# A change to a kernel

A Trainium2 kernel in raw Bass. Each change is traced through the code before it is run; then its result is given, and at the end why.

## The inputs

From the reference program:

~~~python
D_MODEL = 1024
BATCH = 1
SEQ = 256
DEPTH = 2
MOBA_HEADS = 8
HEAD_DIM = 64
MOBA_BLOCK = 256
MOBA_TOPK = 3
MOBA_Q_CHUNK = 16
MLA_HEADS = 8
MLA_Q_LORA = 384
MLA_KV_LORA = 256
MLA_NOPE = 64
MLA_ROPE = 32
MLA_V = 64
ROPE_THETA = 10000.0
DIFF_HEADS = 4
DIFF_QK = 64
DIFF_V = 2 * DIFF_QK
PLE_DIM = 256
Q_BLOCK = 128
NORM_EPS = 1e-5
NEG = -1e30
MOBA_W = MOBA_HEADS * HEAD_DIM
MLA_W = MLA_HEADS * MLA_V
DIFF_W = DIFF_HEADS * DIFF_V
DIFF_QK_W = DIFF_HEADS * 2 * DIFF_QK
IN_SIZES = (MOBA_W, MOBA_W, MOBA_W, MOBA_W,
            MLA_Q_LORA, MLA_KV_LORA, MLA_ROPE, MLA_W,
            DIFF_QK_W, DIFF_QK_W, DIFF_W, DIFF_W)
IN_WIDTH = sum(IN_SIZES)
N_BRANCH = 3
ALPHA = (2 * DEPTH) ** 0.25
BETA = (8 * DEPTH) ** -0.25
D_MIX = D_MODEL
GROUP_DIM = 64
W_A = D_MIX // 4
W_SSD = D_MIX // 2
W_CONF = D_MIX - W_A - W_SSD
A_CONV = 3
SSD_HEAD_DIM = 64
SSD_HEADS = W_SSD // SSD_HEAD_DIM
SSD_GROUPS = 2
SSD_STATE = 128
SSD_CONV = 4
SSD_CHUNK = 128
CONF_KERNEL = 31
def setup_inputs(seed=0):
    out = dict(first_inputs(seed))
    for name, value in second_inputs(seed + 1).items():
        if name != "x":
            out[name + "_2"] = value
    return out
def setup_inputs(seed=0):
    import zlib
    import numpy as np
    out = dict(_drawn_inputs(seed))
    spreads = {}
    factors = {'mla_q_norm_g': 8.0,
     'mla_kv_norm_g': 8.0,
     'diff_lambda': 2.862,
     'diff_subln_g': 8.0,
     'b_merge': 8.0,
     'conf_ln_g_2': 4.339,
     'conf_ln_b_2': 5.741,
     'norm_final_2': 8.107,
     'conv_ssd_b_2': 3.349,
     'ssd_norm_w_2': 3.432,
     'norm_ffn_2': 2.703}
    for name, (base, spread) in spreads.items():
        noise = np.random.default_rng([zlib.crc32(name.encode()), seed]).standard_normal(out[name].shape)
        drawn = base * np.exp(spread * noise) if base else spread * noise
        out[name] = __import__('jax').numpy.asarray(drawn.astype(out[name].dtype))
    for name, factor in factors.items():
        out[name] = (out[name] * factor).astype(out[name].dtype)
    return out
~~~

## The kernel

This version passes the check below. Parts that the changes do not touch are left out, as marked.

~~~python
from contextlib import ExitStack
import numpy as np
import concourse.bass as bass
from concourse import mybir
F32 = mybir.dt.float32
ACT = mybir.ActivationFunctionType
ALU = mybir.AluOpType
AX = mybir.AxisListType
P = 128
S = 256
TT = S // P
D = 1024
DT = D // P
LAYERS = 2
# ... lines 15 to 17 left out
MLA_D = HD + ROPE
# ... lines 19 to 29 left out
BANKS = 4
# ... lines 31 to 79 left out
    def at(self, turn, n):
        return turn * self.per + n
class Groups:
# ... lines 83 to 87 left out
    def index(self, name):
        return self.names.index(name)
# ... lines 90 to 93 left out
    def wait_full(self, eng, turn, name):
        eng.wait_ge(self.full.h, self.full.at(turn, self.index(name) + 1))
        return self.index(name) % BANKS
    def drained_by(self, name):
        return self.drained[self.owner[self.index(name)]].h
    def wait_drained(self, eng, turn, name):
        g = self.index(name)
        s = self.drained[self.owner[g]]
        eng.wait_ge(s.h, s.at(turn, self.nth(g)))
    def wait_bank(self, eng, turn, name):
        g = self.index(name)
        if g >= BANKS:
            self.wait_drained(eng, turn, self.names[g - BANKS])
# ... lines 107 to 155 left out
def build_kernel(nc, a, out):
    ctx = ExitStack()
    with ctx:
# ... lines 159 to 164 left out
        def signal(name, per=0):
            return Signal(sem(name), per)
        bank = [ctx.enter_context(nc.psum_tensor(f"bank{i}", [P, 512], F32)) for i in range(8)]
# ... lines 168 to 174 left out
        xT = sb("xT", [P, DT, S])
# ... lines 176 to 178 left out
        sq = sb("sq", [P, DT, S])
# ... lines 180 to 212 left out
        pleT, merged = aqk, dqk
        r1, ou = qb, kb
# ... lines 215 to 249 left out
        hh = sb_r("h_high", [P, DT, S], m3)
        hl = sb_r("h_low", [P, DT, S], m3)
        m3.close()
        htok = sb("htok", [P, TT, D], m2)
# ... lines 254 to 259 left out
        xgh = sb_r("gathered_high", [P, DT, P], m2)
        xgl = sb_r("gathered_low", [P, DT, P], m2)
# ... lines 262 to 274 left out
        h_part, hh_ready, hl_ready = (signal(n, 4) for n in ("h_tiles_ready", "h_high_ready", "h_low_ready"))
# ... lines 276 to 279 left out
        ones_set = sem("ones_set")
        x0_full, x0_taken = sem("x_transposed"), sem("x_taken")
        x_ready = signal("x_ready", DT)
# ... lines 283 to 285 left out
        dr_v = signal("drained_by_vector", sum(o == "v" for _, o in ORDER1))
        G1 = Groups([x for x in ORDER1 if x[0] not in STEPS], full, dr_a, dr_v)
# ... lines 288 to 297 left out
        halfb = signal("half_bias", 1)
        rope_q, kroped, kall = signal("q_roped", 4), signal("k_roped", 1), signal("k_rope_spread", 1)
        mgd = signal("merged", 8)
# ... lines 301 to 307 stand in the diff
        def slot_e(u):
            return (u + RING) % RING_E
        def expert_unit(u, cols, k):
            return ring_e[:, slot_e(u), 0:k * cols].rearrange("p (k n) -> p k n", n=cols)
        def views(b, n=2):
            return bank[b][:, :].rearrange("p (t s) -> p t s", t=n)
# ... lines 314 to 355 left out
        full2 = signal("group2_full", len(ORDER2))
        over_ready = signal("over_list_ready")
        @block.sync
        def _(sp):
            sp.dma_start(cst[:, :], a["cst"]).then_inc(cst_in, 16)
            sp.dma_start(sq[:, :, :].rearrange("p (t a) s -> p t (a s)", t=TT),
                         a["x"][0].rearrange("(t p) d -> p t d", p=P)).then_inc(x_in, 16)
            with sp.Fori(0, LAYERS) as layer:
                for u, (name, c0, cols, k) in enumerate(UNITS1):
                    s, n = slot_freed(KINDS1, u) if u >= RING else (w_free, u + 1)
                    sp.wait_ge(s.h, s.at(layer, n))
                    src = {"p": "p", "w_a": "w_branch_a", "w_b": "w_branch_b", "w_c": "w_branch_c",
                           "w_pg": "w_ple_gate", "w_uq": "mla_w_uq", "w_ukv": "mla_w_ukv"}.get(name, name)
                    dram = a[src][bass.ds(layer, 1), 0:k * P, c0:c0 + cols] if name != "p" else \
# ... lines 370 to 377 left out
            def at_step(first, n):
                return slice(first, first + n) if isinstance(first, int) else bass.ds(first, n)
# ... lines 380 to 420 left out
                             h[:, :, :].rearrange("p (t a) s -> p t (a s)", t=TT)[:, t, :]).then_inc(out_done, 16)
            sp.wait_ge(out_done, 16 * TT)
        d2a = signal("drained2_by_scalar", sum(o == "a" for _, o in ORDER2))
# ... lines 424 to 430 stand in the diff
        dtb_r = signal("dt_spread", 1)
        em_exp, em_r = signal("decay_exp", 4), signal("decay_cb", 4)
        cf_sum, cf_sq, cf_std, cf_half, cf_t, cf_done = (signal(n, 1) for n in (
# ... lines 434 to 436 left out
        x_up = signal("x_updated")
        pad0 = sem("pads_cleared")
        b1_end = (LAYERS + 1) * DT
# ... lines 440 to 453 left out
        nrm = {n: signal("final_" + n) for n in ("sq", "full", "eps", "std", "rstd", "h")}
        fin_full = signal("result_full")
        @block.tensor
        def _(pe):
# ... lines 458 to 464 left out
            def split_project(b, slot, lo_at, x, count, wait_x=None):
                wh, wl = (w[:, slot, :].rearrange("p (k n) -> p k n", n=S) for w in (whi, wlo))
                for t in range(2):
                    pe.wait_ge(lo_done.h, lo_at + t)
                    cols = slice(t * P, (t + 1) * P)
                    for kk in range(DT):
# ... lines 471 to 474 left out
                        ins = mm(views(b)[:, t, :], wl[:, kk, cols], x[0][:, kk, :], False, kk == DT - 1)
                    ins.then_inc((used if t == 0 else count).h, 1)
            def split_values(b, slot, lo_at, x, count):
                wh, wl = (w[:, slot, :].rearrange("p (k n) -> p k n", n=S) for w in (whi, wlo))
                pe.wait_ge(lo_done.h, lo_at + 1)
                for t in range(TT):
                    rows = slice(t * P, (t + 1) * P)
                    for kk in range(DT):
                        mm(views(b)[:, t, :], x[0][:, kk, rows], wh[:, kk, :], kk == 0, False)
                        mm(views(b)[:, t, :], x[1][:, kk, rows], wh[:, kk, :], False, False)
                        ins = mm(views(b)[:, t, :], x[0][:, kk, rows], wl[:, kk, :], False, kk == DT - 1)
# ... lines 486 to 488 left out
            xtok = sq[:, :, :].rearrange("p (t a) s -> p t (a s)", t=TT)
# ... lines 490 to 496 left out
            def layer_body(layer):
# ... lines 498 to 504 left out
                def take(cols, k):
                    u = turn_to("plain")
                    s = landed[u % RING]
                    pe.wait_ge(s.h, s.at(layer, 16 * (u // RING + 1)))
                    return unit_view(u % RING, cols, k)
                def take_split(name):
                    turn_to("split")
                    q = splits[0]
                    splits[0] += 1
                    assert SPLIT1[q] == name
# ... lines 515 to 524 stand in the diff
                def values(name, w, x, k):
                    b = begin(name)
                    for t in range(TT):
# ... lines 528 to 531 left out
                def scores(n):
# ... lines 533 to 536 left out
                    elif kind == "diff":
# ... lines 538 to 545 left out
                    def qk(m):
# ... lines 547 to 549 left out
                        part = slice(HD * (m % 2), HD * (m % 2) + HD)
# ... lines 551 to 586 left out
                def wait_x(pair):
                    pe.wait_ge(xl_ready.h, xl_ready.at(layer, pair + 1))
                for name, who in ORDER1:
# ... lines 590 to 625 left out
                    elif name[:2] == "pl":
                        j = int(name[2])
                        if j == 0:
                            w = take(1024, 2)
                            G1.wait_drained(pe, layer, "pt")
                        project(name, w[:, :, 256 * j:256 * j + 256], peT, 2)
                    elif name[:2] == "uq":
                        if name == "uq0":
                            pe.wait_ge(ms_done.h, ms_done.at(layer, 1))
                        project(name, take(192, 3), cn, 3, m=MLA_D)
                    elif name[:1] == "r":
                        if name == "rk":
                            G1.wait_drained(pe, layer, "mc2")
                            src, width = kr[0:MLA_D, :], S
                        else:
                            j = int(name[2])
                            G1.wait_drained(pe, layer, f"uq{j}")
                            src, width = qb[0:MLA_D, 2 * j:2 * j + 2, :], 2 * S
                        b = begin(name)
                        mm(bank[b][0:MLA_D, 0:width], cst[0:MLA_D, C_ROT:C_ROT + MLA_D], src,
                           True, True).then_inc(full.h, 1)
                    elif name[:2] == "kn":
                        j = int(name[2])
                        if j == 0:
                            w = take(1024, 2)
# ... lines 651 to 657 left out
                    elif name[:2] == "mv":
# ... lines 659 to 665 left out
                    elif name[:2] == "dn":
# ... lines 667 to 671 left out
                    elif name[:2] in ("ba", "bb", "bc"):
                        j, c = int(name[2]), "abc".index(name[1])
                        if j % 2 == 0:
                            w = take(512, 4)
                        if j == 0:
# ... lines 677 to 698 stand in the diff
                        split_project(begin(name), *take_split(name), wait_x if name == "aq0" else None)
                assert unit[0] == len(UNITS1)
            with pe.Fori(0, LAYERS) as layer:
# ... lines 702 to 713 left out
            def take(cols, k):
                u = turn_to("plain")
                unit_wait(pe, first_units + u)
                return unit_view(u % RING, cols, k)
            def take_split(count):
# ... lines 719 to 721 left out
                return q % 2, 2 * (first_splits + q) + 1, (hh, hl), count
            def wait_h(k):
                return lambda pair: pe.wait_ge(hl_ready.h, hl_ready.at(k, pair + 1))
            def mixer(m):
                def begin(name):
                    return G2.wait_bank(pe, m, name)
                def project(name, w, x, k=DT):
                    b = begin(name)
                    for t in range(2):
                        for kk in range(k):
# ... lines 732 to 747 stand in the diff
                        for t in range(TT):
                            for kk in range(DT):
                                ins = mm(bank[b][:, 8 * t:8 * t + 8], h[:, kk, t * P:(t + 1) * P],
                                         w[:, kk, :], kk == 0, kk == DT - 1)
                        ins.then_inc(full2.h, 1)
                    elif name == "acs":
# ... lines 754 to 758 left out
                        mm(bank[b][:, 8:16], cst[:, C_TRI:C_TRI + P], x[:, 1, :], False, True).then_inc(
                            full2.h, 1)
                    elif name[:3] == "acb":
# ... lines 762 to 769 left out
                        ins.then_inc(full2.h, 1)
                    elif name[:2] == "xt":
# ... lines 772 to 777 left out
                        ins.then_inc(full2.h, 1)
                    elif name[:2] == "cb":
# ... lines 780 to 784 left out
                        mm(bank[b][:, S:S + P], xc[:, 4 + g, P:S], xc[:, 6 + g, P:S], True, True).then_inc(full2.h, 1)
                    elif name in ("cm", "cv"):
# ... lines 787 to 789 left out
                        mean(name, gc if name == "cm" else sq, (0, 1) if name == "cm" else (4, 5), 0, KV_LORA).then_inc(full2.h, 1)
                    elif name[:2] == "ys":
                        j = int(name[2])
                        if j == 0:
                            G2.wait_drained(pe, m, "xt1")
                        pe.wait_ge(em_r.h, em_r.at(m, 2 * j + 2))
                        b = begin(name)
                        for hh in range(4 * j, 4 * j + 4):
                            dst = views(b)[HD * (hh % 2):HD * (hh % 2) + HD, (hh % 4) // 2, :]
                            mm(dst, xdt[:, 0, hh * HD:(hh + 1) * HD], em[:, hh, 0:S], True, False)
                            ins = mm(dst[:, P:S], xdt[:, 1, hh * HD:(hh + 1) * HD], em[:, hh, S:S + P], False, True)
                        ins.then_inc(full2.h, 1)
                    elif name == "gn":
                        pe.wait_ge(yz_sq.h, yz_sq.at(m, 1))
                        begin(name)
                        mean(name, sq, (0, 1), 0, KV_LORA)
                        mean(name, sq, (2, 3), 1, KV_LORA).then_inc(full2.h, 1)
                    elif name[:2] == "wo":
                        if name == "wo0":
                            G2.wait_drained(pe, m, "ab")
                            pe.wait_ge(yn_done.h, yn_done.at(m, 1))
                            pe.wait_ge(cf_done.h, cf_done.at(m, 1))
                        project(name, take(256, 8), cat)
# ... lines 813 to 820 stand in the diff
                    pe.wait_ge(nrm["h"].h, n - 1)
            def down(w, x):
                for kk in range(2):
                    for t in range(DT):
# ... lines 825 to 834 left out
            pe.wait_ge(hl_ready.h, hl_ready.at(1, 4))
            with pe.Fori(0, FD // 2) as jj:
                for u in range(6):
                    owed[0] = owed_by(ffn_at + u)
                    if u < 4:
                        q = len(SPLIT2) + u
                        split_project(u, q % 2, jj * 8 + (2 * (first_splits + q) + 1), (hh, hl), ff_full)
# ... lines 842 to 851 left out
            down(take(1024, 2), hf[:, 0]).then_inc(ff_down.h, 1)
            mixer(1)
            norm(2)
            w = take(8, 8)
            for t in range(TT):
                for kk in range(DT):
                    ins = mm(bank[1][:, 8 * t:8 * t + 8], h[:, kk, t * P:(t + 1) * P], w[:, kk, :],
                             kk == 0, kk == DT - 1)
# ... lines 860 to 973 left out
        def _(act):
            def fn(dst, src, func, **kw):
                return nc.scalar.activation(dst, src, func, **kw)
# ... lines 977 to 995 left out
            for b in range(4):
                act.wait_ge(x0_full, b + 1)
                copy(xT[:, 2 * b:2 * b + 2, :], views(b)).then_inc(x_ready.h, 2)
            def layer_body(layer):
                def drain(name, dst, scale=1.0, rows=slice(0, P)):
# ... lines 1001 to 1024 left out
                def gate_tanh(names, first):
                    for i, name in enumerate(names):
# ... lines 1027 to 1029 left out
                        fn(tmp[:, i, :], bank[b][:, :], ACT.Tanh, scale=0.5).then_inc(z_tanh.h, 1)
# ... lines 1031 to 1053 left out
                fn(lam[:, 0:2], lam[:, 0:2], ACT.Exp).then_inc(lame.h, 1)
# ... lines 1055 to 1069 left out
                for i, name in enumerate(("mc0", "mc1")):
                    b = G1.wait_full(act, layer, name)
                    copy(cq[:, 2 * i:2 * i + 2, :], views(b))
                    fn(gates[:, 2 * i:2 * i + 2, :], views(b), ACT.Square).then_inc(dr_a.h, 1)
# ... lines 1074 to 1077 left out
                fn(gates[:, 4, :], views(b)[:, 0, :], ACT.Square)
                copy(kr[HD:MLA_D, :], views(b)[HD:MLA_D, 1, :]).then_inc(dr_a.h, 1)
                G1.wait_drained(act, layer, "ms")
                fn(rstd[:, 0:2, :], rstd[:, 0:2, :], ACT.Sqrt).then_inc(ms_std.h, 1)
# ... lines 1082 to 1087 left out
                for j in range(4):
                    drain(f"uq{j}", qb[0:MLA_D, 2 * j:2 * j + 2, :], MLA_D ** -0.5, slice(0, MLA_D))
                for j in range(4):
                    drain(f"kn{j}", kb[0:HD, 2 * j:2 * j + 2, :], 1.0, slice(0, HD))
# ... lines 1092 to 1094 left out
                copy(kb[HD:MLA_D, :, :], kr[HD:MLA_D, :].unsqueeze(1).broadcast_to([ROPE, HEADS, S])).then_inc(
# ... lines 1096 to 1100 left out
                fn(gates[:, 0:4, :], y[:, 8:12, :], ACT.Square).then_inc(dn_sq.h, 1)
# ... lines 1102 to 1108 left out
                fn(rstd[:, :, :], rstd[:, :, :], ACT.Sqrt).then_inc(dn_std.h, 1)
# ... lines 1110 to 1121 left out
                for j in range(4):
                    b = G1.wait_full(act, layer, f"pg{j}")
                    if j >= 2:
                        act.wait_ge(r2_ready.h, r2_ready.at(layer, j - 1))
# ... lines 1126 to 1133 stand in the diff
                    act.wait_ge(normed.h, normed.at(layer, t + 1))
                    fn(xT[:, t, :], r1[:, t, :], ACT.Identity, bias=par[:, P_LB + t:P_LB + t + 1]).then_inc(
# ... lines 1136 to 1141 stand in the diff
            def after(m, name):
                i = m * (len(SPLIT2) + 2 * FD) + SPLIT2.index(name)
                def free(t):
                    if t == 0:
                        act.wait_ge(used.h, first_splits + i + 1)
                    else:
                        G2.wait_full(act, m, name)
                if i + 2 < len(split_at2):
                    split2(i + 2, free)
            def high_parts(k):
                for n in range(4):
# ... lines 1153 to 1163 stand in the diff
                b = G2.wait_full(act, m, "gg")
                fn(ta[:, 0], views(b), ACT.Tanh, scale=0.5).then_inc(d2a.h, 1)
                after(m, "gg")
                after(m, "gv")
                b = G2.wait_full(act, m, "ac")
# ... lines 1169 to 1172 left out
                for j in range(4):
                    b = G2.wait_full(act, m, f"xb{j}")
# ... lines 1175 to 1177 left out
                for j in range(4):
                    act.wait_ge(xc_half.h, xc_half.at(m, j + 1))
                    fn(xth[:, 2 * j:2 * j + 2, :], xc[:, 2 * j:2 * j + 2, :], ACT.Tanh).then_inc(xc_t.h, 1)
                act.wait_ge(dt_neg.h, dt_neg.at(m, 1))
                act.wait_ge(par2_in.h, par2_in.at(m, par2_in.per))
                fn(bc[:, 8:16], bc[:, 8:16], ACT.Exp)
                fn(dtt[:, 2, :], dtt[:, 1, :], ACT.Exp).then_inc(dte.h, 1)
                act.wait_ge(dt_w.h, dt_w.at(m, 1))
                fn(dtt[:, 4, :], dtt[:, 3, :], ACT.Ln).then_inc(dtl.h, 1)
                for j in range(2):
                    b = G2.wait_full(act, m, f"z{j}")
                    if j == 0:
                        G2.wait_drained(act, m, "gv")
                    fn(ta[:, j], views(b), ACT.Tanh, scale=0.5).then_inc(z_t.h, 1)
                for j in range(4):
                    G2.wait_drained(act, m, f"acb{j}")
                    fn(em[:, 2 * j:2 * j + 2, :], em[:, 2 * j:2 * j + 2, :], ACT.Exp).then_inc(em_exp.h, 1)
                for g in range(2):
                    b = G2.wait_full(act, m, f"cb{g}")
                    copy(cbm[:, g, :], bank[b][:, 0:384]).then_inc(d2a.h, 1)
                G2.wait_drained(act, m, "cm")
                fn(sq[:, 4:6, :], gc[:, :, :], ACT.Square).then_inc(cf_sq.h, 1)
                G2.wait_drained(act, m, "cv")
                fn(rs2[:, 1, :], rs2[:, 1, :], ACT.Sqrt).then_inc(cf_std.h, 1)
                act.wait_ge(yz_r.h, yz_r.at(m, 1))
                fn(sq[:, 0:4, :], cat[:, 2:6, :], ACT.Square).then_inc(yz_sq.h, 1)
                G2.wait_drained(act, m, "gn")
                fn(rs2[:, 2:4, :], rs2[:, 2:4, :], ACT.Sqrt).then_inc(yz_std.h, 1)
                act.wait_ge(cf_half.h, cf_half.at(m, 1))
                fn(yt[:, :, :], gc[:, :, :], ACT.Tanh).then_inc(cf_t.h, 1)
                if m == 0:
# ... lines 1209 to 1219 stand in the diff
                def free(t):
                    if t == 0:
                        act.wait_ge(used.h, jj * 4 + (first_splits + len(SPLIT2) + g + 1))
# ... lines 1223 to 1225 left out
            with act.Fori(0, FD // 2) as jj:
                for half in range(2):
                    act.wait_ge(ff_full.h, jj * 4 + (2 * half + 1))
                    fn(ta[:, half], views(2 * half), ACT.Tanh, scale=0.5).then_inc(ff_t.h, 1)
                    after_up(jj, 2 * half)
                    after_up(jj, 2 * half + 1)
            act.wait_ge(ff_full.h, 2 * FD - 1)
            fn(ta[:, 0], views(0), ACT.Tanh, scale=0.5).then_inc(ff_t.h, 1)
# ... lines 1234 to 1240 stand in the diff
            for n in range(4):
                act.wait_ge(htok_full.h, n + 1)
                copy(htok[:, n // 2, (n % 2) * 512:(n % 2) * 512 + 512], bank[4 + n][:, :]).then_inc(htok_ready.h, 1)
# ... lines 1244 to 1246 left out
            def tanh(turn, s):
                act.wait_ge(g_full.h, turn * HS + s + 1)
                fn(ta[:, 0], views(0), ACT.Tanh, scale=0.5).then_inc(mo_t.h, 1)
# ... lines 1250 to 1304 left out
        def _(dve):
            link_at = [0, 0]
            def tt_(dst, x, z, op):
                return nc.vector.tensor_tensor(dst, x, z, op)
# ... lines 1309 to 1319 left out
            def layer_body(layer):
                turn[0] = layer
                def drain(name, dst):
                    b = G1.wait_full(dve, layer, name)
                    nc.vector.tensor_copy(dst, views(b)).then_inc(dr_v.h, 1)
# ... lines 1325 to 1352 left out
                def silu2(name, i, k):
                    b = G1.wait_full(dve, layer, name)
                    dve.wait_ge(z_tanh.h, z_tanh.at(layer, k + 1))
                    stt(zs[:, 2 * k:2 * k + 2, :], tmp[:, i, :].rearrange("p (t s) -> p t s", t=2), 1.0,
                        views(b), ALU.add, ALU.mult).then_inc(dr_v.h, 1)
# ... lines 1358 to 1360 left out
                def x_low(i):
                    dve.wait_ge(xh_ready.h, xh_ready.at(layer, i + 1))
                    pair = slice(2 * i, 2 * i + 2)
                    tt_(xl[:, pair, :], xT[:, pair, :], xh[:, pair, :].bitcast(F32), ALU.subtract).then_inc(
                        xl_ready.h, 1)
                for i in range(4):
                    dve.wait_ge(x_ready.h, x_ready.at(layer, 2 * i + 2))
                    nc.vector.tensor_copy(xh[:, 2 * i:2 * i + 2, :], xT[:, 2 * i:2 * i + 2, :]).then_inc(
# ... lines 1369 to 1389 left out
                ts(rstd[:, 0:2, :], views(b), 1e-6, None, ALU.add).then_inc(dr_v.h, 1)
# ... lines 1391 to 1397 left out
                def rope(name, dst, j):
                    b = G1.wait_full(dve, layer, name)
                    n = 1 if name == "rk" else 2
                    r = slice(HD, MLA_D)
                    def table(c):
                        return cst[r, c:c + S].unsqueeze(1).broadcast_to([ROPE, n, S])
                    got = bank[b][r, 0:n * S].rearrange("p (t s) -> p t s", t=n)
                    turned = rot[r, j % 2, 0:n * S].rearrange("p (t s) -> p t s", t=n)
                    tt_(turned, got, table(C_SIN), ALU.mult).then_inc(dr_v.h, 1)
# ... lines 1407 to 1412 left out
                for t in range(TT):
                    b = G1.wait_full(dve, layer, f"mv{t}")
                    nc.vector.tensor_copy(mv[:, t, :], bank[b][:, :]).then_inc(dr_v.h, 1)
# ... lines 1416 to 1426 left out
                for j in range(2):
                    b = G1.wait_full(dve, layer, f"dn{j}")
                    ts(rstd[:, 2 * j:2 * j + 2, :], views(b), 1e-5, None, ALU.add).then_inc(dr_v.h, 1)
# ... lines 1430 to 1436 left out
                for c, br in enumerate("abc"):
                    for j in range(4):
# ... lines 1439 to 1441 left out
                        dst = merged[:, 2 * j:2 * j + 2, :]
                        if c == 0:
                            stt(dst, g, 1.0, views(b), ALU.add, ALU.mult).then_inc(dr_v.h, 1)
                            continue
                        u = tmp[:, j % 2, :].rearrange("p (t s) -> p t s", t=2)
                        stt(u, g, 1.0, views(b), ALU.add, ALU.mult).then_inc(dr_v.h, 1)
                        G1.wait_drained(dve, layer, f"b{br}{j}")
                        if c == 2:
                            dve.wait_ge(mgd.h, mgd.at(layer, j + 1))
                        tt_(dst, dst, u, ALU.add).then_inc(mgd.h, 1)
                for j in range(4):
                    G1.wait_drained(dve, layer, f"ou{j}")
                    stt(r1[:, 2 * j:2 * j + 2, :], xT[:, 2 * j:2 * j + 2, :], ALPHA, ou[:, 2 * j:2 * j + 2, :],
                        ALU.mult, ALU.add).then_inc(r_ready.h, 1)
                for j in range(4):
                    G1.wait_drained(dve, layer, f"pg{j}")
                    u = tmp[:, j % 2, :].rearrange("p (t s) -> p t s", t=2)
                    link(stt(u, u, 1.0, pleT[:, 2 * j:2 * j + 2, :], ALU.add, ALU.mult))
# ... lines 1460 to 1467 stand in the diff
                link(nc.vector.reciprocal(rstd[:, 0, :], rstd[:, 0, :]))
                for t in range(DT):
                    stt(r1[:, t, :], r1[:, t, :], par[:, P_LG + t:P_LG + t + 1], rstd[:, 0, :],
                        ALU.mult, ALU.mult).then_inc(normed.h, 1)
            dve.wait_ge(x0_full, 4)
            with dve.Fori(0, LAYERS) as layer:
# ... lines 1474 to 1485 stand in the diff
                dve.wait_ge(par2_in.h, par2_in.at(m, par2_in.per))
                for c0, c1 in ((Q_CS, Q_DS), (Q_CC, Q_CCB), (Q_CG, Q_CB + 2)):
# ... lines 1488 to 1491 left out
                dve.wait_ge(std_ready.h, std_ready.at(m, 1))
                link(nc.vector.reciprocal(rs2[:, 0, :], rs2[:, 0, :]))
                for t in range(DT):
                    ins = stt(h[:, t, :], xT[:, t, :], q2[:, Q_NM + t:Q_NM + t + 1], rs2[:, 0, :],
# ... lines 1496 to 1502 stand in the diff
                stt(gp[:, :, CONF_TAPS - 1:], ta[:, 0], 1.0, views(b), ALU.add, ALU.mult).then_inc(d2v.h, 1)
                G2.wait_drained(dve, m, "gv")
                def conv(dsts, srcs, cols, bias, k0, k1):
                    for k in range(k0, k1):
                        for dst, src, c, bb in zip(dsts, srcs, cols, bias):
                            x = src[:, k:k + S]
                            if k == 0 and bb is not None:
                                ins = ts(dst, x, q2[:, c:c + 1], q2[:, bb:bb + 1], ALU.mult, ALU.add)
                            elif k == 0:
# ... lines 1512 to 1522 left out
                G2.wait_drained(dve, m, "ac")
                tt_(ap_[:, :, A_TAPS - 1:], acs_b[:, :, :], views(b), ALU.mult).then_inc(d2v.h, 1)
                G2.wait_drained(dve, m, "ax")
# ... lines 1526 to 1529 left out
                for j in range(4):
                    G2.wait_drained(dve, m, f"xb{j}")
# ... lines 1532 to 1538 left out
                tt_(v2, bank[b][:, 0:16].rearrange("p (t e) -> p t e", t=TT),
                    bc[:, 0:8].unsqueeze(1).broadcast_to([P, TT, 8]), ALU.add).then_inc(d2v.h, 1)
                G2.wait_drained(dve, m, "dt")
# ... lines 1542 to 1554 left out
                stt(dtt[:, 7, :].rearrange("p (t e) -> p t e", t=TT),
                    dtt[:, 6, :].rearrange("p (t e) -> p t e", t=TT), -1.0,
                    bc[:, 8:16].unsqueeze(1).broadcast_to([P, TT, 8]), ALU.mult, ALU.mult).then_inc(dta.h, 1)
                dve.wait_ge(dta.h, dta.at(m, 1))
                nc.vector.tensor_copy(dtb[:, :, :, :].rearrange("p t e k -> p (t e) k"),
                                      dtt[:, 7, :].unsqueeze(2).broadcast_to([P, TT * 8, P])).then_inc(dtb_r.h, 1)
# ... lines 1561 to 1570 left out
                G2.wait_drained(dve, m, "acs")
                for j in range(4):
                    b = drain(f"acb{j}")
                    mask = cst[:, C_MASKT:C_MASKT + S]
                    for t in range(2):
                        e = 2 * j + t
                        stt(em[:, e, 0:S], views(b)[:, t, :], acs[:, 0, e:e + 1], mask, ALU.subtract, ALU.add)
                        ins = stt(em[:, e, S:384], views(b)[:, t, P:S], acs[:, 1, e:e + 1], mask[:, 0:P],
                                  ALU.subtract, ALU.add)
                    ins.then_inc(d2v.h, 1)
                for t in range(TT):
                    b = drain(f"xt{t}")
                    tt_(xdt[:, t, :].rearrange("p (e d) -> p e d", d=HD),
                        bank[b][:, :].rearrange("p (e d) -> p e d", d=HD),
                        dtt[:, 6, 8 * t:8 * t + 8].unsqueeze(2).broadcast_to([P, 8, HD]), ALU.mult).then_inc(d2v.h, 1)
                for j in range(4):
                    dve.wait_ge(em_exp.h, em_exp.at(m, j + 1))
                    G2.wait_drained(dve, m, f"cb{j // 2}")
                    tt_(em[:, 2 * j:2 * j + 2, :], em[:, 2 * j:2 * j + 2, :],
                        cbm[:, j // 2:j // 2 + 1, :].broadcast_to([P, 2, 384]), ALU.mult).then_inc(em_r.h, 1)
                b = drain("cm")
                tt_(gc[:, :, :], gc[:, :, :], views(b)[:, 0:1, :].broadcast_to([P, 2, S]), ALU.subtract).then_inc(d2v.h, 1)
# ... lines 1593 to 1601 left out
                G2.wait_drained(dve, m, "ys1")
# ... lines 1603 to 1621 left out
                for j in range(4):
                    b = drain(f"wo{j}")
                    tt_(xT[:, 2 * j:2 * j + 2, :], xT[:, 2 * j:2 * j + 2, :], views(b), ALU.add).then_inc(d2v.h, 1)
                G2.wait_drained(dve, m, "wo3")
# ... lines 1626 to 1629 left out
            def norm(n, dst, w):
                dve.wait_ge(nrm["full"].h, n)
                ts(rs2[:, 0, :], views(0)[:, 0, :], 1e-5, None, ALU.add).then_inc(nrm["eps"].h, 1)
                dve.wait_ge(nrm["std"].h, n)
                link(nc.vector.reciprocal(rs2[:, 0, :], rs2[:, 0, :]))
                for t in range(DT):
# ... lines 1636 to 1643 stand in the diff
                for j in range(4):
                    tt_(xT[:, 2 * j:2 * j + 2, :], xT[:, 2 * j:2 * j + 2, :], views(4 + j), ALU.add).then_inc(x_up.h, 1)
            mixer(0)
# ... lines 1647 to 1661 left out
            dve.wait_ge(x_up.h, 4)
            mixer(1)
            norm(2, h, Q_NF)
            def spread(x):
                return x.broadcast_to([P, TT, 8])
            desc = cst[:, C_DESC:C_DESC + 8].unsqueeze(1).broadcast_to([P, TT, 8])
            dve.wait_ge(rt_full.h, 1)
            link(nc.vector.tensor_copy(lg[:, :, 0, :], bank[1][:, 0:16].rearrange("p (t e) -> p t e", t=TT)))
            def choose(src, to, top):
                link(nc.vector.tensor_reduce(lg[:, :, 4, top:top + 1], lg[:, :, src, :], AX.X, ALU.max))
                link(tt_(lg[:, :, to, :], lg[:, :, src, :], spread(lg[:, :, 4, top:top + 1]), ALU.is_equal))
# ... lines 1673 to 1678 left out
            tt_(lg[:, :, 5, 0:1], lg[:, :, 4, 1:2], lg[:, :, 4, 0:1], ALU.subtract).then_inc(rt_top.h, 1)
# ... lines 1680 to 1691 left out
            slots = cst[:, C_IOTA:C_IOTA + P].unsqueeze(1).broadcast_to([P, TT, P])
            def pick_slots(turn, where, e):
                tt_(pick[:, :, :], slots, where[:, :, bass.ds(e, 1)].broadcast_to([P, TT, P]),
                    ALU.is_equal).then_inc(picked.h, 1)
                dve.wait_ge(picked.h, picked.at(turn, 1))
            def pick_gates(e):
                tt_(pickg[:, :, :], pick[:, :, :], gmat[:, :, bass.ds(e, 1)].broadcast_to([P, TT, P]),
# ... lines 1699 to 1720 left out
            def low(turn, q, s=0):
                u = [n for n, kind in enumerate(KINDS_E) if kind == "split"][q]
                for k in (0, 2):
                    dve.wait_ge(eh_done.h, turn * 56 + s * 8 + (2 * q + k // 2 + 1))
                    tt_(quarter(ewl[:, q % 2], k), quarter(ring_e[:, slot_e(u)], k),
                        quarter(ewh[:, q % 2], k).bitcast(F32), ALU.subtract).then_inc(ev_done.h, 1)
            def gathered_low(turn, half):
                dve.wait_ge(xg_ready.h, xg_ready.at(turn, half + 1))
                part = slice(4 * half, 4 * half + 4)
                tt_(xgl[:, part, :], views(5 + half, 4), xgh[:, part, :].bitcast(F32), ALU.subtract).then_inc(
                    xgl_ready.h, 1)
            def expert(turn, ahead=None):
# ... lines 1733 to 1751 left out
                nc.vector.tensor_copy(ye[:, 512:D], bank[4][:, :]).then_inc(ye_v.h, 1)
                if ahead is not None:
                    gathered_low(ahead, 1)
                for j, b in enumerate((0, 1, 2, 7)):
                    dve.wait_ge(comb_full.h, comb_full.at(turn, j + 1))
                    tt_(xT[:, 2 * j:2 * j + 2, :], xT[:, 2 * j:2 * j + 2, :], views(b), ALU.add).then_inc(comb.h, 1)
# ... lines 1758 to 1784 left out
        def _(pool):
            nc.gpsimd.memset(ones[:, 0], 1.0 / D).then_inc(ones_set, 1)
# ... lines 1787 to 1795 left out
            def low(slot, q_slot, hi_at):
                for t in range(2):
                    pool.wait_ge(hi_done.h, hi_at + t)
                    nc.gpsimd.tensor_tensor(half_of(wlo[:, q_slot, :], t), half_of(ring[:, slot, :], t),
                                            half_of(whi[:, q_slot, :], t).bitcast(F32), ALU.subtract).then_inc(
# ... lines 1801 to 1803 left out
            with pool.Fori(0, LAYERS) as layer:
                pool.wait_ge(x_ready.h, x_ready.at(layer, DT))
# ... lines 1806 to 1813 left out
            for m in range(LAYERS):
                if m == 0:
                    pool.wait_ge(x_ready.h, b1_end)
# ... lines 1817 to 1819 left out
                else:
                    pool.wait_ge(x_up.h, 4)
# ... lines 1822 to 1831 left out
            def low_e(turn, q, s=0):
                u = [n for n, kind in enumerate(KINDS_E) if kind == "split"][q]
                for k in (0, 2):
                    pool.wait_ge(eh_done.h, turn * 56 + s * 8 + (2 * q + k // 2 + 1))
                    nc.gpsimd.tensor_tensor(quarter(ewl[:, q % 2], k), quarter(ring_e[:, slot_e(u)], k),
                                            quarter(ewh[:, q % 2], k).bitcast(F32), ALU.subtract).then_inc(
# ... lines 1838 to 1888 left out
~~~

## The check

Each version is built for the chip and then run in the instruction-level simulator with its race detector on. The run must end, and the outputs must be finite and agree with the reference within bounds. A version can fail by a data race, a semaphore race, a deadlock, NaN or inf, wrong values, a read of memory that it has not written, or a refusal by the build. The simulator fills memory that was never written with NaN and refuses most reads of bytes that still belong to an earlier tile.

## Change 1, to the kernel above

~~~diff
--- before.py
+++ after.py
@@ -301,7 +301,8 @@
         r_ready = signal("r_ready", 4)
         r2_ready = signal("r_gated", 4)
         ln_sq, ln_std, normed = (signal(n, k) for n, k in (
-            ("ln_squares", 1), ("ln_std", 1), ("ln_scaled", DT)))
+            ("ln_squares", 4), ("ln_std", 1), ("ln_scaled", DT)))
+        centred = signal("ln_centred", 3)
         vlink = signal("vector_step", 34)
         def unit_view(slot, cols, k):
             return ring[:, slot, 0:k * cols].rearrange("p (k n) -> p k n", n=cols)
@@ -424,7 +425,7 @@
         d2v = signal("drained2_by_vector", sum(o == "v" for _, o in ORDER2))
         G2 = Groups(ORDER2, full2, d2a, d2v)
         par2_in = signal("mixer_params_landed", 16)
-        sq_ready, std_ready = signal("norm_squares", 1), signal("norm_std", 1)
+        sq_ready, std_ready = signal("norm_squares", 4), signal("norm_std", 1)
         xc_half, xc_t, xc_done = signal("xbc_conv", 4), signal("xbc_tanh", 4), signal("xbc_done", 4)
         z_t = signal("gate_z_tanh", 2)
         dte, dtl, dta = signal("dt_exp", 1), signal("dt_ln", 1), signal("dt_done", 1)
@@ -515,10 +516,12 @@
                     return q % 2, lo_done.at(layer, 2 * q + 1), (xh, xl), full
                 def begin(name):
                     return G1.wait_bank(pe, layer, name)
-                def project(name, w, x, k, m=P):
+                def project(name, w, x, k, m=P, wait_x=None):
                     b = begin(name)
                     for t in range(2):
                         for kk in range(k):
+                            if wait_x and t == 0 and kk % 2 == 0:
+                                wait_x(kk // 2)
                             ins = mm(views(b)[0:m, t, :], w[:, kk, t * m:(t + 1) * m], x[:, kk, :],
                                      kk == 0, kk == k - 1)
                     ins.then_inc(full.h, 1)
@@ -677,22 +680,18 @@
                             pe.wait_ge(gated.h, gated.at(layer, {"a": 1, "c": 2, "b": 3}[name[1]]))
                         project(name, w[:, :, 256 * (j % 2):256 * (j % 2) + 256], y[:, 4 * c:4 * c + 4, :], 4)
                     elif name[:2] == "ou":
-                        if name == "ou0":
-                            pe.wait_ge(mgd.h, mgd.at(layer, 8))
-                        project(name, take(256, 8), merged, 8)
+                        project(name, take(256, 8), merged, 8, wait_x=None if name != "ou0" else (
+                            lambda j: pe.wait_ge(mgd.h, mgd.at(layer, 5 + j))))
                     elif name[:2] == "pg":
-                        if name == "pg0":
-                            pe.wait_ge(r_ready.h, r_ready.at(layer, 4))
-                        project(name, take(256, 8), r1, 8)
+                        project(name, take(256, 8), r1, 8, wait_x=None if name != "pg0" else (
+                            lambda j: pe.wait_ge(r_ready.h, r_ready.at(layer, 1 + j))))
                     elif name in ("lm", "lv"):
-                        if name == "lm":
-                            pe.wait_ge(r2_ready.h, r2_ready.at(layer, 4))
-                        else:
-                            pe.wait_ge(ln_sq.h, ln_sq.at(layer, 1))
                         b = begin(name)
                         owed[0] = w_free if name == "lm" else None
-                        src = merged if name == "lm" else sq
+                        src, ready = (merged, r2_ready) if name == "lm" else (sq, ln_sq)
                         for kk in range(DT):
+                            if kk % 2 == 0:
+                                pe.wait_ge(ready.h, ready.at(layer, kk // 2 + 1))
                             ins = mm(views(b)[:, 0, :], ONES[D], src[:, kk, :], kk == 0, kk == DT - 1)
                         ins.then_inc(full.h, 1)
                     else:
@@ -732,16 +731,18 @@
                             ins = mm(views(b)[:, t, :], w[:, kk, t * P:(t + 1) * P], x[:, kk, :],
                                      kk == 0, kk == k - 1)
                     ins.then_inc(full2.h, 1)
-                def mean(name, src, tiles, t=0, width=D):
+                def mean(name, src, tiles, t=0, width=D, wait_x=None):
                     b = G2.index(name) % BANKS
                     for n, kk in enumerate(tiles):
+                        if wait_x and kk % 2 == 0:
+                            wait_x(kk // 2)
                         ins = mm(views(b)[:, t, :], ONES[width], src[:, kk, :], n == 0, n == len(tiles) - 1)
                     return ins
                 for name, _ in ORDER2:
                     if name == "ms":
-                        pe.wait_ge(sq_ready.h, sq_ready.at(m, 1))
                         begin(name)
-                        mean(name, sq, range(DT)).then_inc(full2.h, 1)
+                        mean(name, sq, range(DT), wait_x=lambda j: pe.wait_ge(
+                            sq_ready.h, sq_ready.at(m, j + 1))).then_inc(full2.h, 1)
                     elif name == "dt":
                         w = take(8, 8)
                         b = begin(name)
@@ -813,8 +814,11 @@
                     else:
                         split_project(begin(name), *take_split(full2), wait_h(2 * m) if name == "gg" else None)
             def norm(n):
-                pe.wait_ge(nrm["sq"].h, n)
+                if n < 3:
+                    G2.wait_drained(pe, n - 1, [f"wo{j}" for j in range(4) if G2.index(f"wo{j}") % BANKS == 0][0])
                 for kk in range(DT):
+                    if kk % 2 == 0:
+                        pe.wait_ge(nrm["sq"].h, 4 * (n - 1) + kk // 2 + 1)
                     ins = mm(views(0)[:, 0, :], ONES[D], sq[:, kk, :], kk == 0, kk == DT - 1)
                 ins.then_inc(nrm["full"].h, 1)
                 if n > 1:
@@ -1126,8 +1130,12 @@
                     fn(tmp[:, j % 2, :], bank[b][:, :], ACT.Tanh, scale=0.5).then_inc(dr_a.h, 1)
                     if j >= 2:
                         after(f"mg{8 + j}")
-                G1.wait_drained(act, layer, "lm")
-                fn(sq[:, :, :], r1[:, :, :], ACT.Square).then_inc(ln_sq.h, 1)
+                for j in range(4):
+                    if j < 3:
+                        act.wait_ge(centred.h, centred.at(layer, j + 1))
+                    else:
+                        G1.wait_drained(act, layer, "lm")
+                    fn(sq[:, 2 * j:2 * j + 2, :], r1[:, 2 * j:2 * j + 2, :], ACT.Square).then_inc(ln_sq.h, 1)
                 G1.wait_drained(act, layer, "lv")
                 fn(rstd[:, 0, :], rstd[:, 0, :], ACT.Sqrt).then_inc(ln_std.h, 1)
                 for t in range(DT):
@@ -1136,6 +1144,8 @@
                         x_ready.h, 1)
             with act.Fori(0, LAYERS) as layer:
                 layer_body(layer)
+            def square(j):
+                return fn(sq[:, 2 * j:2 * j + 2, :], xT[:, 2 * j:2 * j + 2, :], ACT.Square)
             def split2(i, free, times=0, u=None):
                 n = first_units + (split_at2[i] if u is None else u)
                 split(n % RING, times + 16 * (n // RING + 1), i % 2, free)
@@ -1153,11 +1163,12 @@
                     act.wait_ge(h_part.h, h_part.at(k, n + 1))
                     copy(hh[:, 2 * n:2 * n + 2, :], h[:, 2 * n:2 * n + 2, :]).then_inc(hh_ready.h, 1)
             def mixer(m):
-                if m:
-                    act.wait_ge(x_up.h, 4)
-                else:
-                    act.wait_ge(x_ready.h, b1_end)
-                fn(sq[:, :, :], xT[:, :, :], ACT.Square).then_inc(sq_ready.h, 1)
+                for j in range(4):
+                    if m:
+                        act.wait_ge(x_up.h, j + 1)
+                    elif j == 0:
+                        act.wait_ge(x_ready.h, b1_end)
+                    square(j).then_inc(sq_ready.h, 1)
                 G2.wait_drained(act, m, "ms")
                 fn(rs2[:, 0, :], rs2[:, 0, :], ACT.Sqrt).then_inc(std_ready.h, 1)
                 high_parts(2 * m)
@@ -1209,11 +1220,13 @@
                     after(m, "z0")
                     after(m, "z1")
             def norm(n):
-                fn(sq[:, :, :], xT[:, :, :], ACT.Square).then_inc(nrm["sq"].h, 1)
+                for j in range(4):
+                    if n < 3:
+                        G2.wait_drained(act, n - 1, f"wo{j}")
+                    square(j).then_inc(nrm["sq"].h, 1)
                 act.wait_ge(nrm["eps"].h, n)
                 fn(rs2[:, 0, :], rs2[:, 0, :], ACT.Sqrt).then_inc(nrm["std"].h, 1)
             mixer(0)
-            G2.wait_drained(act, 0, "wo3")
             norm(1)
             high_parts(1)
             def after_up(jj, g):
@@ -1234,7 +1247,6 @@
             after_up(0, 2 * FD - 2)
             after_up(0, 2 * FD - 1)
             mixer(1)
-            G2.wait_drained(act, 1, "wo3")
             norm(2)
             act.wait_ge(rt_top.h, 1)
             fn(lg[:, :, 6, 0:1], lg[:, :, 5, 0:1], ACT.Exp).then_inc(rt_exp.h, 1)
@@ -1460,8 +1472,10 @@
                     stt(merged[:, 2 * j:2 * j + 2, :], u, 0.5, r1[:, 2 * j:2 * j + 2, :], ALU.mult, ALU.add).then_inc(
                         r2_ready.h, 1)
                 b = G1.wait_full(dve, layer, "lm")
-                tt_(r1[:, :, :], merged[:, :, :], views(b)[:, 0:1, :].broadcast_to([P, DT, S]),
-                    ALU.subtract).then_inc(dr_v.h, 1)
+                for j in range(4):
+                    pair = slice(2 * j, 2 * j + 2)
+                    tt_(r1[:, pair, :], merged[:, pair, :], views(b)[:, 0:1, :].broadcast_to([P, 2, S]),
+                        ALU.subtract).then_inc((centred if j < 3 else dr_v).h, 1)
                 b = G1.wait_full(dve, layer, "lv")
                 ts(rstd[:, 0, :], views(b)[:, 0, :], 1e-5, None, ALU.add).then_inc(dr_v.h, 1)
                 dve.wait_ge(ln_std.h, ln_std.at(layer, 1))
@@ -1474,12 +1488,11 @@
                 layer_body(layer)
             assert link_at[0] == vlink.per, f"vector steps of a layer: {link_at[0]}"
             turn[0], link_at[0] = LAYERS, 0
-            def low_parts(k):
-                for n in range(4):
-                    dve.wait_ge(hh_ready.h, hh_ready.at(k, n + 1))
-                    pair = slice(2 * n, 2 * n + 2)
-                    tt_(hl[:, pair, :], h[:, pair, :], hh[:, pair, :].bitcast(F32), ALU.subtract).then_inc(
-                        hl_ready.h, 1)
+            def low_part(k, n):
+                dve.wait_ge(hh_ready.h, hh_ready.at(k, n + 1))
+                pair = slice(2 * n, 2 * n + 2)
+                tt_(hl[:, pair, :], h[:, pair, :], hh[:, pair, :].bitcast(F32), ALU.subtract).then_inc(
+                    hl_ready.h, 1)
             def mixer(m):
                 def drain(name):
                     return G2.wait_full(dve, m, name)
@@ -1496,7 +1509,9 @@
                               ALU.mult, ALU.mult)
                     if t % 2:
                         ins.then_inc(h_part.h, 1)
-                low_parts(2 * m)
+                        if t > 1:
+                            low_part(2 * m, t // 2 - 1)
+                low_part(2 * m, 3)
                 dve.wait_ge(pad0, 3)
                 b = drain("gv")
                 G2.wait_drained(dve, m, "gg")
@@ -1636,8 +1651,10 @@
                     ins = stt(dst[:, t, :], xT[:, t, :], q2[:, w + t:w + t + 1], rs2[:, 0, :], ALU.mult, ALU.mult)
                     if n == 1 and t % 2:
                         ins.then_inc(h_part.h, 1)
+                        if t > 1:
+                            low_part(1, t // 2 - 1)
                 if n == 1:
-                    low_parts(1)
+                    low_part(1, 3)
                 else:
                     ins.then_inc(nrm["h"].h, 1)
             def add_sums():
~~~

### Trace

**Step 1. Hunks in order.**
- `ln_sq` goes to 4 per layer; `centred` is new with 3 per layer.
- `sq_ready` goes to 4 per mixer.
- `project` gains `wait_x`, called at t == 0 and even kk.
- `ou0` waits `mgd` 5..8 by pair, and `pg0` waits `r_ready` 1..4 by pair. `lm`/`lv` wait `r2_ready`/`ln_sq` by pair.
- `mean` gains `wait_x`, used by `ms`.
- PE `norm` waits the bank-0 `wo` drain for n < 3, then `nrm["sq"]` by pair.
- ACT squares `sq` in four pairs in the layer, `mixer` and `norm`. Two `wo3` waits move into `norm`.
- DVE splits the centring of `r1` into four instructions.
- `low_parts` becomes `low_part`, interleaved one pair behind the writes of `h`.

**Step 2. `ou0`.** Does `mgd` 5+j mean that merged pair j is final? DVE increments `mgd` only for c = 1 and c = 2: 1..4 for c = 1, 5..8 for c = 2. Pair 0 is final at 5, pair 3 at 8. PE calls `wait_x(kk // 2)` at kk = 0, 2, 4, 6, which gives 5, 6, 7, 8 plus 8 per layer. By kk = 7 all are met, so t = 1 and `ou1`..`ou3` need nothing more. `begin` still precedes the first matmul. `take` is now ahead of the `mgd` wait; the producers of `mgd` need the b-groups and the `mg` groups, which PE has already issued, so no cycle arises. The body of `turn_to` is left out.

**Step 3. `pg0`.** DVE increments `r_ready` once after each r1 pair. PE waits 1, 2, 3, 4 at kk = 0, 2, 4, 6, then reads r1 pair kk // 2. DVE meanwhile writes r1 pairs not yet read, so addresses are disjoint. DVE's wait on `ou{j}` needs PE to have finished `ou`, which stands earlier in program order. ACT writes `tmp` only after `pg0` is full, which still implies `r_ready` 4, so the order against older readers of `tmp` stays.

**Step 4. `lm`.** DVE writes merged pair j with `.then_inc(r2_ready)`. Could PE's `ou` still be reading merged? The write follows `pg{j}` drained, and PE matmuls complete in program order, so `ou` is finished. PE reads pair 0 at `r2_ready` 1 while DVE writes pair 1: disjoint. The bank of `lm` is guarded by `begin`. `owed[0] = w_free` still comes after `begin` and before the matmuls.

**Step 5. Centring and `lv`.** DVE does pair 0, 1, 2 with `centred`, pair 3 with `dr_v`. So `dr_v` still gets one increment for `lm`, on the last reader of the bank. The broadcast `[P, 2, S]` matches both other shapes; only one operand is PSUM.

ACT for j = 0..2 waits `centred.at(layer, j + 1)`: 1, 2, 3 in layer 0, then 4, 5, 6. For j = 3 it waits `lm` drained. Each Square reads exactly the r1 pair just released. Can it overwrite `sq` too early? `centred` 1 follows `lm` full; the former readers of `sq` are `lv` of the previous layer, finished before `normed` and `x_ready`, and the input transposes. Other layer uses of `sq`, if any, lie in left-out lines, but the earliest Square is still behind `lm` full.

PE `lv` waits `ln_sq` 1..4, then 5..8: four increments per layer, `per` = 4, consistent. DVE rescales r1 only after `ln_std`, which follows `lv` full and hence all four Squares. `link` is not used in the changed lines, so the 34-step assertion is untouched.

**Step 6. `mixer` head.** For m = 0, ACT waits `x_ready` `b1_end` at j = 0, covering all xT pairs. For m = 1 it waits `x_up` 1, 2, 3, 4, each following DVE's write of that xT pair. DVE then writes later pairs while ACT reads earlier ones: disjoint.

PE `ms` waits `sq_ready` 1..4, then 5..8. Only the first wait now precedes the bank write. For m = 1, is that bank free after `x_up` 1? `add_sums` reads `views(4 + j)`, banks 4..7; `ms` uses a bank in 0..3. The FFN readers of banks 0..3 produce `hf`, which the last `down` reads before `ff_down`, ahead of any `x_up`. So the bank is free. `sq`'s last reader, PE in `norm(1)`, finished before `nrm["eps"]`, which ACT waited for. DVE writes `h` only after `std_ready`, and itself waits `x_up` 4.

Other callers of `mean` pass no `wait_x`, so tile tuples such as (4, 5) are unaffected.

**Step 7. `norm`.** ACT for n = 1 waits `wo0` drained, then squares pair 0. `wo{j}` drains when DVE has added into xT pair j, matching `square(j)`. Does PE still read `sq` for `gn`/`cv`? Those matmuls precede `wo0` on PE, which completes in order, so no. xT pairs 1..3 written by DVE meanwhile are disjoint.

PE writes bank 0. Without the full `wo3` chain, the reader to fear is the `wo` group in bank 0. With four consecutive names and 4 banks, exactly one `wo{j}` has index % 4 == 0, and PE waits for its drain. A DVE read of another `wo` bank does not collide. The text of `ORDER2` is left out, but `wo` is the tail that `norm` follows.

Counts: `nrm["sq"]` waits are 1..4 for n = 1, 5..8 for n = 2, 9..12 for n = 3; ACT increments four per call. For n = 3 neither side adds a drain wait; the call site in ACT is unprinted and unaltered, and all squares still follow whatever it waits for. The first `nrm["sq"]` increment then orders bank 0 as the single increment did, because the preceding waits on ACT come before `square(0)`.

After `norm(1)`, PE begins the FFN at `hl_ready.at(1, 4)`, which follows DVE's read of bank 0 and all `wo` drains.

**Step 8. `low_part`.** Does DVE wait on something it feeds later? At t = 3 it has incremented `h_part` twice and waits `hh_ready` n = 0, count 1; ACT's copy for pair 0 needs `h_part` 1. At t = 5 it needs pair 1, at t = 7 pair 2, then pair 3 after the loop. ACT runs `high_parts` directly after its Sqrt, so no cycle forms. The indices k are 0, 1, 2 as before, four increments each.

Is DVE's own read of `h` ordered after its write? The `h_part` increment at odd t, ACT's copy and `hh_ready` make a completed chain. Can `hl` be overwritten under PE? Earlier split projections are finished before `wo0`, or before `ff_down` for k = 2, both ahead of the new writes. In `norm`, only n == 1 enters this path; `ins` for n > 1 still carries `nrm["h"]`.

**Step 9. Build matters.** One semaphore is added; the total in use cannot be formed from printed lines. `square` is defined before `mixer` and `norm` call it. No SBUF grows, and operands keep their engines and memories.

**Step 10. Weighing.** No fault was found. The riskiest new access is PE's write to bank 0 in `norm` while DVE still drains the other `wo` groups; the `G2.wait_drained(pe, n - 1, ...)` line closes it. Next is ACT's early overwrite of `sq`, closed by `wo0` coming after `gn` on PE. What remains is hidden text: other waiters of the widened signals and the semaphore total. The forecast is a pass.

Verdict before the run: it passes the check (chance of passing: 88 in 100).

### Result

The version passed the check.

## Why change 1 passed

A near version failed with a data race:

~~~text
PsumBankConflict: PSUM bank conflict (core 0): PE WRITE(bank0) and the earlier DVE READ(bank0) both use PSUM bank 0, partitions 0-31, and nothing orders them: the earlier instruction is DVE instruction #552 and engine PE is only synchronized with DVE instructions through #551.
Prior Instruction I-8481 : DVE TensorTensor wait:S[group2_full]>=29 out=[dt.float32@xT_set+512:[[2048, 128], [1, 512]]] in=[dt.float32@xT_set+512:[[2048, 128], [1, 512]], dt.float32@bank0_set:[[512, 128], [1, 512]]] op=AluOpType.add  update:S[drained2_by_vector]++1
[cut]
~~~

From that version to this one:

~~~diff
--- before.py
+++ after.py
@@ -815,4 +815,6 @@
                         split_project(begin(name), *take_split(full2), wait_h(2 * m) if name == "gg" else None)
             def norm(n):
+                if n < 3:
+                    G2.wait_drained(pe, n - 1, [f"wo{j}" for j in range(4) if G2.index(f"wo{j}") % BANKS == 0][0])
                 for kk in range(DT):
                     if kk % 2 == 0:
~~~

The change moves ACT's `square(0)` in `norm` from behind `wo3` to behind `G2.wait_drained(act, n - 1, f"wo{j}")` with j = 0. PE's first `nrm["sq"]` wait therefore orders PE only behind the drain of `wo0`. PE then writes `views(0)`, which is bank 0, so the owner of bank 0 among the `wo` groups must be drained first. The added `G2.wait_drained(pe, n - 1, ...)` does that.

The near version lacks just that wait. Its message has DVE #552 reading bank0 into xT_set+512, with PE synchronized only through #551. Offset 512 is 2 × 256, so the pair is j = 1. The wait `group2_full` >= 29 gives index 28, and 28 % 4 = 0. So #552 drains `wo1` from bank 0; #551 is likely the `wo0` drain. The PE write is likely the first matmul of `norm(1)`; the printed part of the message does not name it.

Before the change, `G2.wait_drained(act, 0, "wo3")` stood ahead of the single Square of `norm(1)` and covered `wo1` too.

The deciding rule comes from the message. The Trainium skill's PSUM page agrees: TensorE and VectorE may not use one bank and quadrant at once, and the hardware does not arbitrate.

The trace in hindsight. The forecast was right. Step 7 decided it: it named bank 0 as the danger in `norm` and closed it with the new PE wait. Step 7 left open which `wo` group owns bank 0 and took the four names as consecutive; the message's 29 settles that `wo1` has index 28. Its closing of `norm(3)` rested on an unprinted ACT call site. Step 5 rested partly on left-out uses of `sq`, step 2 on the unseen body of `turn_to`, and step 9 on a semaphore total that cannot be formed. The pass settles these doubts for the checker's run.

To carry over. When one wait on the last of several drains is split into waits per piece, list the PSUM banks that the old wait also freed. Give the engine that writes such a bank its own wait on that bank's reader.
